# A change to a kernel

A Trainium2 kernel in Tile. Each change is traced through the code before it is run; then its result is given, and at the end why.

## The inputs

From the reference program:

~~~python
D_MODEL = 1024
BATCH = 1
SEQ = 1024
DEPTH = 1
HEAD_DIM = 64
N_HEADS = D_MODEL // HEAD_DIM
N_FOX_HEADS = N_HEADS // 2
N_SB_HEADS = N_HEADS - N_FOX_HEADS
FOX_WIDTH = N_FOX_HEADS * HEAD_DIM
SB_WIDTH = N_SB_HEADS * HEAD_DIM
MIX_WIDTH = FOX_WIDTH + SB_WIDTH
IN_COLS = 3 * FOX_WIDTH + N_FOX_HEADS + 3 * SB_WIDTH
D_FF = ((8 * D_MODEL // 3 + 127) // 128) * 128
CONV_WIDTH = 3
BLOCK_Q = 128
EPS = 1e-6
kernel_name = "hybrid_fox_stickbreaking_convffn"
_drawn_inputs = setup_inputs
def setup_inputs(seed: int = 0) -> dict:
    key = jax.random.key(seed)
    ks = jax.random.split(key, 13)
    f32 = jnp.float32
    x = jax.random.normal(ks[0], (BATCH, SEQ, D_MODEL), f32)
    attn_norm_g = 1.0 + 0.05 * jax.random.normal(ks[1], (DEPTH, D_MODEL), f32)
    w_in = jax.random.normal(ks[2], (DEPTH, D_MODEL, IN_COLS), f32) * D_MODEL ** -0.5
    forget_bias = (jnp.linspace(1.0, 6.0, N_FOX_HEADS, dtype=f32)[None, :]
                   + 0.1 * jax.random.normal(ks[3], (DEPTH, N_FOX_HEADS), f32))
    fox_out_g = 1.0 + 0.05 * jax.random.normal(ks[4], (DEPTH, FOX_WIDTH), f32)
    sb_out_g = 1.0 + 0.05 * jax.random.normal(ks[5], (DEPTH, SB_WIDTH), f32)
    w_out = jax.random.normal(ks[6], (DEPTH, MIX_WIDTH, D_MODEL), f32) * MIX_WIDTH ** -0.5
    ffn_norm_g = 1.0 + 0.05 * jax.random.normal(ks[7], (DEPTH, D_MODEL), f32)
    w_up = jax.random.normal(ks[8], (DEPTH, D_MODEL, 2 * D_FF), f32) * D_MODEL ** -0.5
    conv_w = jax.random.normal(ks[9], (DEPTH, CONV_WIDTH, 2 * D_FF), f32) * CONV_WIDTH ** -0.5
    conv_b = 0.02 * jax.random.normal(ks[10], (DEPTH, 2 * D_FF), f32)
    w_down = jax.random.normal(ks[11], (DEPTH, D_FF, D_MODEL), f32) * D_FF ** -0.5
    final_norm_g = 1.0 + 0.05 * jax.random.normal(ks[12], (D_MODEL,), f32)
    return {"x": x, "attn_norm_g": attn_norm_g, "w_in": w_in, "forget_bias": forget_bias,
            "fox_out_g": fox_out_g, "sb_out_g": sb_out_g, "w_out": w_out,
            "ffn_norm_g": ffn_norm_g, "w_up": w_up, "conv_w": conv_w, "conv_b": conv_b,
            "w_down": w_down, "final_norm_g": final_norm_g}
def setup_inputs(seed=0):
    import zlib
    import numpy as np
    out = dict(_drawn_inputs(seed))
    spreads = {}
    factors = {'conv_b': 5.135}
    for name, (base, spread) in spreads.items():
        noise = np.random.default_rng([zlib.crc32(name.encode()), seed]).standard_normal(out[name].shape)
        drawn = base * np.exp(spread * noise) if base else spread * noise
        out[name] = __import__('jax').numpy.asarray(drawn.astype(out[name].dtype))
    for name, factor in factors.items():
        out[name] = (out[name] * factor).astype(out[name].dtype)
    return out
~~~

## The kernel

This version passes the check below. Parts that the changes do not touch are left out, as marked.

~~~python
from contextlib import ExitStack
from functools import partial
import concourse.bass as bass
import concourse.tile as tile
from concourse import mybir
from concourse.masks import make_identity
from concourse._compat import with_exitstack
F32 = mybir.dt.float32
F32R = mybir.dt.float32r
BF16 = mybir.dt.bfloat16
AF = mybir.ActivationFunctionType
ALU = mybir.AluOpType
PSUM = bass.MemoryType.PSUM
DRAM = bass.MemoryType.DRAM
P = 128
D = 1024
T = 1024
KT = D // P
TB = T // P
NPAIR = 8
NFOX = 4
DFF = 2816
NJ = DFF // P
NPRE = 3
KN = (4, 3, 3)
NCH = len(KN)
PLAIN = 2 * sum(KN)
EPS = 1e-6
NEG = -1.0e30
SCALE = 0.125
CHUNKS = {
# ... lines 32 to 40 left out
C_GA, C_GO, C_GF, C_GL, C_CB, C_CW = 0, 8, 16, 24, 32, 32 + 2 * NJ
NCOL = 32 + 8 * NJ
PORD = ("a11", "s2", "a22", "a12", "s1", "s3", "s4")
PORD_D = ("a11", "a22", "s1", "s2", "a12", "s4", "s3")
ONTO = {"s2": "a11", "s4": "s1", "s3": "a11"}
LO_UP = ("s3", "s1")
LO_FIRST = ("a11", "a22", "a12")
ORDER, ORDER_LAST = (0, 1, 3, 2), (0, 1, 3, 2)
LAG, LEAD, RATE, PAUSE, TRC = 3, 40.0, 1.327, 12.0, 0.67
UA = 3
PARTS = ((0, 512), (512, 256), (768, 256))
NORM_AT = ((1, 3), (2, 3), (3, 0))
ROWS_AT = ((1, 6), (2, 6), (3, 1))
FINISH_AT = ((3, 0), (3, 1), (3, 3))
POOL_ROWS = (1, 3, 5, 7)
def f32(ap):
    return ap.bitcast(F32)
@with_exitstack
def layer(ctx, tc, xT, wqk, wv0, wv, wout, wup, wdn, cols, fbias, yT):
    nc = tc.nc
    act = nc.scalar.activation
    ctx.enter_context(tc.manual_schedule(engines={mybir.EngineType.SP}))
    const = ctx.enter_context(tc.tile_pool(name="const", bufs=1))
    dram = ctx.enter_context(tc.tile_pool(name="dram", bufs=1, space=DRAM))
    wraw = ctx.enter_context(tc.tile_pool(name="wraw", bufs=2, side="right"))
    wspl = ctx.enter_context(tc.tile_pool(name="wspl", bufs=3, side="right"))
    ident = const.tile([P, P], F32, name="ident")
    identb = const.tile([P, P], BF16, name="identb")
    ones = const.tile([P, 1], F32, name="ones")
    mask_f = const.tile([P, P], BF16, name="mask_f")
    mask_s = const.tile([P, P], BF16, name="mask_s")
    def constants():
        make_identity(nc, ident)
        nc.vector.tensor_copy(identb, ident)
        nc.vector.memset(ones, 1.0)
        maskw = stg.tile([P, P], F32, name="maskw", tag="full")
        nc.gpsimd.memset(maskw, 0.0)
        nc.gpsimd.affine_select(maskw, maskw, pattern=[[-1, P]], compare_op=ALU.is_ge,
                                fill=NEG, base=0, channel_multiplier=1)
        nc.vector.tensor_copy(mask_f, maskw)
        nc.gpsimd.affine_select(maskw, maskw, pattern=[[-1, P]], compare_op=ALU.is_ge,
                                fill=NEG, base=-1, channel_multiplier=1)
        nc.vector.tensor_copy(mask_s, maskw)
    warm = const.tile([P, 1], F32, name="warm")
    nc.vector.memset(warm, 0.0)
    act(warm, warm, AF.Square)
    col = const.tile([P, NCOL], F32, name="col")
    nc.scalar.dma_start(col, cols)
    fb = const.tile([P, 8], F32, name="fb")
    nc.scalar.dma_start(fb, fbias.to_broadcast([P, 8]))
    rst = const.tile([P, TB], F32, name="rst")
    rg = [const.tile([P, TB], F32, name=f"rg{g}") for g in range(2)]
    ss = [const.tile([P, TB], F32, name=f"ss{g}") for g in range(2)]
    def gcol(base, k):
        return col[:, base + k:base + k + 1]
    wq = []
    class W:
        def __init__(self, src, n, pieces=4, act=False):
            self.act = act
            self.src, self.n, self.pieces, self.done = src, n, pieces, 0
            self.raw = self.hi = self.lo = None
            self.pool, self.tag, self.own = wspl, "w", False
            self.index = len(wq)
            wq.append(self)
        def dma(self, a=0, b=None):
            if self.raw is None:
                self.raw = wraw.tile([P, 1056], F32, name="wraw")
            elif a == 0:
                return
            b = b or self.n
            nc.sync.dma_start(self.raw[:, a:b], self.src[:, a:b])
        def split(self, upto):
            if self.done == 0 and upto > 0:
                self.dma()
                self.hi = self.pool.tile([P, self.n if self.own else 1056], F32R, name=self.tag + "h")
                self.lo = self.pool.tile([P, self.n if self.own else 1056], F32R, name=self.tag + "l")
            while self.done < upto:
# ... lines 118 to 124 left out
                self.done += 1
        def get(self):
            self.split(self.pieces)
            return self.hi, self.lo
        def ahead(self, frac):
            for d in (1, 2):
                if self.index + d < len(wq):
                    n = wq[self.index + d]
                    n.dma()
                    if d == 1:
                        n.split(min(n.pieces, int(frac * n.pieces + 0.01)))
    def mm3(ps, ah, al, bh, bl, start, stop, more=False):
        nc.tensor.matmul(ps, ah, bh, start=start, stop=False, skip_group_check=more)
        nc.tensor.matmul(ps, ah, bl, start=False, stop=False, skip_group_check=more)
        nc.tensor.matmul(ps, al, bh, start=False, stop=stop, skip_group_check=more)
    small = ctx.enter_context(tc.tile_pool(name="small", bufs=4))
    def rsqrt_mean(out, ssum, n, width):
        v = small.tile([P, TB], F32, name="rs_v")[:, :n]
        s = small.tile([P, TB], F32, name="rs_s")[:, :n]
        nc.vector.tensor_scalar(v, ssum, 1.0 / width, EPS, ALU.mult, ALU.add)
        act(s, v, AF.Sqrt)
        nc.vector.reciprocal(s, s)
        t = small.tile([P, TB], F32, name="rs_t")[:, :n]
        nc.vector.tensor_tensor(t, s, s, ALU.mult)
        nc.vector.tensor_tensor(t, t, v, ALU.mult)
        nc.vector.tensor_scalar(t, t, -0.5, 1.5, ALU.mult, ALU.add)
        nc.vector.tensor_tensor(out, s, t, ALU.mult)
    def col_sums(ps, sq, ntb):
        for tb in range(ntb):
            nc.tensor.matmul(ps[:, tb:tb + 1], sq[:, tb * P:(tb + 1) * P], ones,
                             start=True, stop=True)
    def spread(ps, r, tb0, n):
        for j in range(n):
            nc.tensor.transpose(ps[:, j * P:(j + 1) * P],
                                r[:, tb0 + j:tb0 + j + 1].to_broadcast([P, P]), ident)
    def flat(ap):
        return ap.rearrange("p k c -> p (k c)")
    w_qk, w_v, w_o, w_up = {}, {}, {}, {}
    for p in range(NPAIR):
        if p and p % 2 == 0:
            for kh in range(2):
                w_v[p + kh] = W(flat(wv[p // 2 - 1, kh]), 1024)
# ... lines 167 to 178 left out
    ps_p = ctx.enter_context(tc.tile_pool(name="ps_p", bufs=2, space=PSUM))
    qkd = [dram.tile([2, P, T], F32, name=f"qkd{u}") for u in range(2 * NPAIR)]
    vd = [dram.tile([2, T, 2, P], F32, name=f"vd{j}") for j in range(NPAIR // 2)]
    od = [dram.tile([P, T], F32, name=f"od{p}") for p in range(NPAIR)]
    nfd = dram.tile([8, T], F32, name="nfd")
    x2d = [[dram.tile([P, 512], F32, name=f"x2d{m}_{c}") for c in range(2)] for m in range(KT)]
    x2f = [[dram.tile([P, 512], F32, name=f"x2f{m}_{c}") for c in range(2)] for m in range(KT)]
    td = [[dram.tile([P, 512], F32, name=f"td{p}_{i}") for i in range(7)] for p in range(NJ // 2)]
    xpool = ExitStack()
    xgp = xpool.enter_context(tc.tile_pool(name="xgp", bufs=1, side="right"))
    xh = [xgp.tile([P, T], F32R, name=f"xh{k}") for k in range(KT)]
    xl = [xgp.tile([P, T], F32R, name=f"xl{k}") for k in range(KT)]
    attn = ExitStack()
    stg = ctx.enter_context(tc.tile_pool(name="stg", bufs=2))
    rbc = const.tile([P, T], F32, name="rbc")
    qks = ExitStack()
    vsp = qks.enter_context(tc.tile_pool(name="vsp", bufs=3))
    def evac_qk(u, c, ps, pool=None):
        pool = pool or stg
        full = pool.tile([P, 512], F32, name="full")
        nc.vector.scalar_tensor_tensor(full, ps, SCALE if u % 2 == 0 else 1.0,
                                       rbc[:, c * 512:(c + 1) * 512], op0=ALU.mult, op1=ALU.mult)
        hl = pool.tile([P, 2, 512], F32R, name="hl")
        nc.scalar.copy(hl[:, 0, :], full)
        eng = nc.gpsimd if pool is stg else nc.vector
        eng.tensor_tensor(hl[:, 1, :], full, f32(hl[:, 0, :]), ALU.subtract)
        nc.sync.dma_start(qkd[u][:, :, c * 512:(c + 1) * 512].rearrange("h p t -> p h t"), f32(hl))
    def wslice(t, k, n=P):
        return t[:, k * n:(k + 1) * n]
    def qk_unit(u):
        w = w_qk[u]
        box = {}
        def step(c, k):
            if k == 0:
                box[c] = ps_p.tile([P, 512], F32, name="pj")
            wh, wl = w.get()
            sl = slice(c * 512, (c + 1) * 512)
            mm3(box[c], wslice(wh, k), wslice(wl, k), xh[k][:, sl], xl[k][:, sl],
                k == 0, k == KT - 1)
            w.ahead((c * KT + k + 1) / (2 * KT))
            if k == KT - 1:
                evac_qk(u, c, box[c])
# ... lines 221 to 223 left out
    yf = const.tile([P, TB, 8], F32, name="yf")
    def v_quarter(j):
        n = 264 if j == 0 else 256
        box = {}
        def step(tb, k0):
            if k0 == 0:
                box[tb] = ps_p.tile([P, 512], F32, name="pj")
            ps = box[tb]
            sl = slice(tb * P, (tb + 1) * P)
            for k in range(k0, k0 + 2):
                wh, wl = w_v[2 * j + k // 4].get()
                h = wslice(wh, k % 4, n)
                l = wslice(wl, k % 4, n)
                nc.tensor.matmul(ps[:, :n], xh[k][:, sl], h, start=(k == 0), stop=False)
                nc.tensor.matmul(ps[:, :n], xh[k][:, sl], l, start=False, stop=False)
                nc.tensor.matmul(ps[:, :n], xl[k][:, sl], h, start=False, stop=(k == KT - 1))
            if tb > 0:
                w_v[2 * j + 1].ahead((tb * KT + k0 + 2 - KT) / (TB * KT - KT))
            if k0 < KT - 2:
                return
            vs = vsp.tile([P, 2, 4, 64], F32R, name="vs")
# ... lines 245 to 258 left out
    def forget_gate():
        def t(name):
            return small.tile([P, TB * 8], F32, name=name, bufs=1)
# ... lines 262 to 274 left out
    def forget_scan(pool, nm):
        l = fgt["l"]
        nf = stg.tile([8, T], F32, name="nf", tag="hl")
        for c2 in range(2):
            ps = pool.tile([P, 512], F32, name=nm)
# ... lines 280 to 282 left out
            lt = stg.tile([8, 512], F32, name="lt", tag="full")
# ... lines 284 to 287 left out
    with tc.tile_pool(name="ps_0", bufs=6, space=PSUM) as ps0, \
            tc.tile_pool(name="st0", bufs=4) as st0:
        sqa = st0.tile([P, T], F32, name="sqa", bufs=1)
        psq = {}
        xr = []
        for k in range(KT):
            xr.append(st0.tile([P, T], F32, name=f"xr{k}", bufs=1))
# ... lines 295 to 303 left out
        for k in range(KT):
# ... lines 305 to 312 left out
            else:
                sq = st0.tile([P, T], F32, name="sq", bufs=2)
# ... lines 315 to 319 left out
        for k in range(KT):
            if k == KT - 1:
                pss = ps0.tile([P, 512], F32, name="p0")
                col_sums(pss, sqa, TB)
                rsqrt_mean(rst, pss[:, :TB], TB, D)
            for u in range(2):
                wh, wl = w_qk[u].get()
                for c in range(2):
                    if k == 0:
                        psq[u, c] = ps0.tile([P, 512], F32, name="p0")
# ... lines 330 to 334 left out
        for c in range(2):
            pb = ps0.tile([P, 512], F32, name="p0")
# ... lines 337 to 341 left out
    fp = qks.enter_context(tc.tile_pool(name="fp", bufs=2))
    qkp = qks.enter_context(tc.tile_pool(name="qkp", bufs=2))
    vp = qks.enter_context(tc.tile_pool(name="vp", bufs=2))
    bcp = attn.enter_context(tc.tile_pool(name="bcp", bufs=1))
    ptp = attn.enter_context(tc.tile_pool(name="ptp", bufs=2))
    pp = attn.enter_context(tc.tile_pool(name="pp", bufs=4))
    op = attn.enter_context(tc.tile_pool(name="op", bufs=1))
    ps_s = attn.enter_context(tc.tile_pool(name="ps_s", bufs=3, space=PSUM))
    ps_t = attn.enter_context(tc.tile_pool(name="ps_t", bufs=2, space=PSUM))
    ps_o = attn.enter_context(tc.tile_pool(name="ps_o", bufs=1, space=PSUM))
    NQ = 2
    oacc = bcp.tile([P, T], F32, name="oacc")
    qi = []
    ptl = [[bcp.tile([P, 512], F32R, name=f"pt{n}{i}") for n in "hl"] for i in range(2)]
# ... lines 356 to 362 left out
    def defer(n, f):
        pend.append([n, f])
    def tick():
        run = []
        for e in pend:
            e[0] -= 1
            if e[0] < 0:
                run.append(e)
        for e in run:
            pend.remove(e)
            e[1]()
    def load_head(p, hb):
        while fill["ready"] < p:
            step_fill()
        h0 = hb * 64
        q = qkp.tile([P, T], F32R, name="q")
        kh = qkp.tile([P, T], F32R, name="kh")
        kl = qkp.tile([P, T], F32R, name="kl")
        nc.sync.dma_start(f32(q), qkd[2 * p][:, h0:h0 + 64, :])
        for s, t in enumerate((kh, kl)):
            for r in (0, 64):
                nc.sync.dma_start(f32(t[r:r + 64]), qkd[2 * p + 1][s, h0:h0 + 64, :])
        heads[p, hb] = [q, kh, kl, None, None]
    def load_v(p, hb):
        vt = vp.tile([P, TB, P], F32R, name="vt")
        nc.sync.dma_start(f32(vt), vd[p // 2][p % 2, :, hb, :].rearrange("(b t) c -> t b c", t=P))
        heads[p, hb][3] = vt
        if p < NFOX:
            fbt = fp.tile([P, T + 1], F32, name="fbt")[:, :T]
            hd = 2 * p + hb
            nc.sync.dma_start(fbt, nfd[hd:hd + 1, :].to_broadcast([P, T]))
            heads[p, hb][4] = fbt
        if hb == 0:
            heads["o", p] = op.tile([P, T], F32, name="ot")
    def score(p, hb, i, ws):
# ... lines 398 to 400 left out
        w = pp.tile([P, T], F32, name="w")
        ws[i] = w
        m = None
        if not fox:
            if len(qi) < NQ:
                qi.append(fp.tile([P, T + 1], F32, name="fbt"))
# ... lines 407 to 409 left out
        for c0, cn in CHUNKS[i]:
            s = ps_s.tile([P, 512], F32, name="s")
            qb = q[:, i * P:(i + 1) * P]
            diag = c0 <= i * P < c0 + cn
            nc.tensor.matmul(s[:, :cn], qb, kh[:, c0:c0 + cn], start=True, stop=False)
            nc.tensor.matmul(s[:, :cn], qb, kl[:, c0:c0 + cn], start=False, stop=not diag)
            if diag:
                o = i * P - c0
                nc.tensor.matmul(s[:, o:o + P], identb, mask_f if fox else mask_s,
                                 start=False, stop=True)
            un = min(cn, n - c0)
            if fox:
                m2 = small.tile([P, 1], F32, name="m")
                nc.vector.tensor_tensor_reduce(
                    out=w[:, c0:c0 + un], in0=s[:, :un], in1=fbt[:, c0:c0 + un], scale=-1.0,
                    scalar=3.0e38 if m is None else m, op0=ALU.add, op1=ALU.min, accum_out=m2)
                m = m2
            else:
                act(qt[:, T - n + c0:T - n + c0 + un], s[:, :un], AF.Sigmoid, scale=-1.0)
                act(w[:, c0:c0 + un], s[:, :un], AF.Sigmoid)
        if fox:
            l = small.tile([P, 1], F32, name="l")
            act(w[:, :n], w[:, :n], AF.Exp, scale=-1.0, bias=m, accum_out=l)
            def rest():
                nc.vector.reciprocal(l, l)
                nc.gpsimd.tensor_scalar(w[:, :n], w[:, :n], l, 1.0, ALU.mult, ALU.mult)
        else:
            def rest():
                rev = slice(T - 1, T - n - 1 if n < T else None, -1)
                nc.vector.tensor_tensor_scan(qt[:, rev], qt[:, rev], qt[:, rev], 1.0, ALU.mult, ALU.bypass)
                nc.gpsimd.tensor_tensor(w[:, :n], w[:, :n], qt[:, T - n + 1:T + 1], ALU.mult)
        defer(0, rest)
    def trans(g, mm, ws, box):
        last = mm == g
        z = P if last else 0
        tp = ps_t.tile([P, 512], F32, name="tp")
        for a, kb in enumerate((2 * mm + 1, 2 * mm)):
            for b in range(2):
                if kb > 2 * g + b:
                    continue
                nc.tensor.transpose(tp[:, a * 256 + b * P:a * 256 + (b + 1) * P],
                                    ws[2 * g + b][:, kb * P:(kb + 1) * P], ident)
        if last:
            ph, pl = ptl[count[1] % 2]
            count[1] += 1
        else:
            ph = ptp.tile([P, 512], F32R, name="ph")
            pl = ptp.tile([P, 512], F32R, name="pl")
# ... lines 458 to 460 left out
    def pv(p, hb, g, mm, box):
        vt = heads[p, hb][3]
        if mm == 0:
            box["o"] = ps_o.tile([P, 256], F32, name="o")
        o = box["o"]
        ph, pl = box[mm]
        for a, kb in enumerate((2 * mm + 1, 2 * mm)):
            sl = slice(a * 256, (a + 1) * 256)
            nc.tensor.matmul(o, vt[:, kb, :], ph[:, sl], start=(mm == 0 and a == 0), stop=False)
            nc.tensor.matmul(o, vt[:, kb, :], pl[:, sl], start=False, stop=(mm == g and a == 1))
        if mm == g:
            h0 = hb * 64
            r, r2 = slice(h0, h0 + 64), slice(64 - h0, 128 - h0)
            ot = heads["o", p]
            def fold():
                tm = op.tile([P, 256], F32, name="tm")
                nc.vector.tensor_copy(tm[r], o[r2])
                nc.vector.tensor_tensor(ot[r, g * 256:(g + 1) * 256], o[r], tm[r], ALU.add)
            defer(0, fold)
    def finish(p):
        ot = heads["o", p]
        g = 0 if p < NFOX else 1
        def go():
# ... lines 484 to 490 left out
            sq = pp.tile([P, T], F32, name="osq", tag="w")
# ... lines 492 to 495 left out
            if p == NFOX - 1:
                defer(12, partial(sums, oacc, ps_p, "pj"))
            elif p == NPAIR - 1:
                fill["sums"] = partial(sums, oacc)
        def sums(sq, pool, nm):
            pss = pool.tile([P, 512], F32, name=nm)
            col_sums(pss, sq, TB)
            rsqrt_mean(rg[g], pss[:, :TB], TB, D // 2)
        defer(0, go)
    def attention_stream():
        hs = [(p, hb) for p in range(NPAIR) for hb in range(2)]
        prev = []
        yield 0, partial(load_v, 0, 0)
        for n, (p, hb) in enumerate(hs):
            ws = {}
            order = ORDER_LAST if n == len(hs) - 1 else ORDER
            for gi, g in enumerate(order):
                if gi == 1 and n + 1 < len(hs):
                    yield 0, partial(load_head, *hs[n + 1])
                    yield 0, partial(load_v, *hs[n + 1])
# ... lines 516 to 523 left out
                for mm in range(g + 1):
                    prev.append(pvs[mm])
                    prev += tr[mm + LAG:mm + LAG + 1]
                if n == len(hs) - 1:
                    if gi == 1:
                        prev += [(0, partial(load_og, 4)), (0, partial(load_og, 5))]
# ... lines 530 to 536 left out
    def group_spread(g, dst, pool, nm):
        for c in range(2):
            pb = pool.tile([P, 512], F32, name=nm)
            spread(pb, rg[g], 4 * c, 4)
            nc.scalar.copy(dst[:, c * 512:(c + 1) * 512], pb)
    def load_og(p, last=False):
        if p == NPAIR - 1:
            raw = heads["o", p]
        else:
            raw = stg.tile([P, T], F32, name="oraw", tag="hl")
            nc.sync.dma_start(raw, od[p])
        pool = fill["ogp"] if p < NFOX else fill["ogs"]
        hi = pool.tile([P, T], F32R, name=f"ogh{p}")
        lo = pool.tile([P, T], F32R, name=f"ogl{p}")
        act(hi, raw, AF.Copy, scale=gcol(C_GO, p))
        nc.vector.scalar_tensor_tensor(lo, raw, gcol(C_GO, p), f32(hi), op0=ALU.mult, op1=ALU.subtract)
        fill["og"][p] = (hi, lo)
    def open_out():
        xpool.close()
        fill["ogs"] = osx.enter_context(tc.tile_pool(name="ogs", bufs=1, side="right"))
        fill["ogp"] = ogf.enter_context(tc.tile_pool(name="ogp", bufs=1, side="right"))
        group_spread(0, rbc, ps_p, "pj")
        fill["og"] = {}
        for p in range(4):
            load_og(p)
    def out_step(part, m, c, k, ps):
        og = fill["og"]
        sl = slice(c * 512, (c + 1) * 512)
        w = w_o[part, m // 2]
        wh, wl = w.get()
        kk = (m % 2) * 4 + k
        oh, ol = og[k if part == 0 else 4 + k]
        mm3(ps, wslice(wh, kk), wslice(wl, kk), oh[:, sl], ol[:, sl], k == 0, k == 3)
        return w, sl
    def fox_out():
        box = {}
        def step(m, c, k):
            if c == 0 and k == 0:
                box["x"] = stg.tile([P, T], F32, name="xin", tag="hl")
                nc.sync.dma_start(box["x"], xT[m * P:(m + 1) * P, :])
            if k == 0:
                box["p"] = ps_p.tile([P, 512], F32, name="pj")
            w, sl = out_step(0, m, c, k, box["p"])
            w.ahead(((m % 2) * 8 + c * 4 + k + 1) / 16)
            if k == 3:
                t = stg.tile([P, 512], F32, name="t1", tag="full")
# ... lines 583 to 589 left out
    def fill_stream():
        yield from v_quarter(0)
        yield 0, forget_gate
        for p in range(1, NPAIR):
# ... lines 594 to 596 left out
            if p == 1:
                yield 0, partial(forget_scan, ps_p, "pj")
            yield from qk_unit(2 * p + 1)
            yield 0, partial(fill.__setitem__, "ready", p)
        yield 0, open_out
        yield PAUSE, lambda: None
        yield from fox_out()
    fs = fill_stream()
    tf = ta = 0.0
    def step_fill():
        nonlocal tf
        nxt = next(fs, None)
        if nxt is None:
            return False
        tf += nxt[0]
        nxt[1]()
        return True
    def fill_to(t):
        while tf < t and step_fill():
            pass
    fill_to(10.0)
# ... lines 618 to 627 left out
    for m in range(2):
        box[m] = ps_p.tile([P, 512], F32, name="pj")
    for k in range(4):
        out_step(1, 0, 0, k, box[0])
    w_o[1, 0].ahead(0.5)
    fill["sums"](ps_t, "tp")
    for k in range(4):
        out_step(1, 1, 0, k, box[1])
    w_o[1, 0].ahead(1.0)
    group_spread(1, rbc, ps_s, "s")
    attn.close()
    qks.close()
    ogf.close()
    x2x = ExitStack()
    b1p = ctx.enter_context(tc.tile_pool(name="b1p", bufs=1))
    sp_ = ctx.enter_context(tc.tile_pool(name="sp_", bufs=1))
    x2p = x2x.enter_context(tc.tile_pool(name="x2p", bufs=1))
    ps_u = ctx.enter_context(tc.tile_pool(name="ps_u", bufs=6, space=PSUM))
    def halves(pool, name):
        return [[pool.tile([P, 512], F32R, name=f"{name}{n}{k}") for n in "hl"] for k in range(4)]
    b11, b21 = halves(b1p, "b11"), halves(b1p, "b21")
    x2 = {}
    def load_x2(m, c):
        x2[m, c] = x2p.tile([P, 512], F32, name=f"x2_{m}_{c}")
        nc.sync.dma_start(x2[m, c], x2d[m][c])
    for m in range(4):
        load_x2(m, 0)
    turn = [0]
    def bank():
        turn[0] += 1
        if (turn[0] - 1) % 8 < 6:
            return ps_u.tile([P, 512], F32, name="u")
        return ps_p.tile([P, 512], F32, name="pj")
    def norm_cols(sqs, n):
        pn = bank()
        for tb in range(n):
            for i, sq in enumerate(sqs):
                nc.tensor.matmul(pn[:, tb:tb + 1], sq[:, tb * P:(tb + 1) * P], ones,
                                 start=(i == 0), stop=(i == len(sqs) - 1))
        rr = small.tile([P, TB], F32, name="rr")
        rsqrt_mean(rr[:, :n], pn[:, :n], n, D)
        return rr
    def norm_rows(rr, n, dst):
        pb = bank()
        spread(pb, rr, 0, n)
        nc.scalar.copy(dst, pb[:, :n * P])
    def split(dst, src, eng=None):
        nc.scalar.copy(dst[0], src)
        (eng or nc.vector).tensor_tensor(dst[1], src, f32(dst[0]), ALU.subtract)
    def normed(k, c):
        t = x2[k, c]
        nc.vector.scalar_tensor_tensor(t, t, gcol(C_GF, k), rbc[:, c * 512:(c + 1) * 512],
                                       op0=ALU.mult, op1=ALU.mult)
        return t
    sqs = {}
    for c in range(2):
        sl = slice(c * 512, (c + 1) * 512)
        for m in range(KT):
            if (m, c) not in x2:
                load_x2(m, c)
            if c == 0:
                if m + 4 < KT and (m + 4, 0) not in x2:
                    load_x2(m + 4, 0)
                if m >= 4:
                    for q in (2 * m - 8, 2 * m - 7):
                        load_x2(q, 1)
            if c == 0 and m < 2:
                ps = box[m]
            else:
                ps = bank()
                for k in range(4):
                    w, _ = out_step(1 + c, m, c, k, ps)
                    w.ahead(((m % 2) * 4 + k + 1) / 8)
            t = stg.tile([P, 512], F32, name="t1", tag="full")
# ... lines 702 to 704 left out
            if m == 0:
                if c == 1:
                    rr = norm_cols(sqs[0], 4)
                sqa = x2p.tile([P, 512], F32, name="sqa")
                act(sqa, x2[m, c], AF.Square)
            else:
                sq = stg.tile([P, 512], F32, name="sq", tag="hl")
                act(sq, x2[m, c], AF.Square)
                if m < KT - 1:
                    nc.gpsimd.tensor_tensor(sqa, sqa, sq, ALU.add)
                else:
                    sqs[c] = (sqa, sq)
            if c == 1:
                if m == 1:
                    norm_rows(rr, 4, rbc[:, :512])
                elif m > 1:
                    for k in (m - 2,) if m < 6 else (2 * m - 8, 2 * m - 7):
                        f = normed(k, 0)
                        split(b11[k] if k < 4 else b21[k - 4], f)
    osx.close()
    tp_ = ctx.enter_context(tc.tile_pool(name="tblk", bufs=1, side="right"))
    t2, t4, t1, t3, b22 = (halves(tp_, n) for n in ("t2", "t4", "t1", "t3", "b22"))
    def product(w, o, b, n=4, onto=None):
        ps = onto or bank()
        wh, wl = w
        for k in range(n):
            sl = slice(o + k * P, o + (k + 1) * P)
            mm3(ps, wh[:, sl], wl[:, sl], b[k][0], b[k][1], k == 0 and onto is None, k == n - 1,
                onto is not None)
        return ps
    steps = [("u", j, 4) for j in range(NJ)] + [(c, mp, KN[c]) for c in range(NCH) for mp in range(KT // 2)]
    NS = len(steps)
    st = [dict() for _ in steps]
    def first(j):
        w = w_up[j]
        st[j]["m1"] = product(w.get(), 0, b11)
        w.ahead(0.5)
    def second(j):
        w = w_up[j]
        st[j]["m2"] = product(w.get(), 512, b21)
        w.ahead(1.0)
    first(0)
    rr = norm_cols(sqs[1], 4)
    for q in (3, 7):
        act(x2[q, 1], x2[q, 1], AF.Copy, scale=gcol(C_GF, q))
    norm_rows(rr, 4, rbc[:, 512:])
    first(1)
    first(2)
    stream = [(j, n) for j in range(NS) for n in (PORD if j < NJ else PORD_D)
              if j >= NPRE or n not in ("a11", "a12")]
    made, tiles, plain = {}, {}, {}
    pos = [0]
    def weights(j, half):
        c, i, kn = steps[j]
        if c == "u":
            return flat(wup[2 * i + half])
        o = (sum(KN[:c]) * KT + (2 * i + half) * kn) * 2 * P * P
        return wdn[o:o + 2 * kn * P * P].rearrange("(p c) -> p c", p=P)
    def raws(j):
        if j < NS and "g" not in st[j]:
            for n, half in (("v", 1), ("g", 0)):
                t = wraw.tile([P, 1056], F32, name="wraw")[:, :2 * P * steps[j][2]]
                st[j][n] = t
                nc.sync.dma_start(t, weights(j, half))
        if j == NS:
            for q in range(2):
                plain[q] = wraw.tile([P, 1056], F32, name="wraw")
                o = (PLAIN * KT + 8 * q) * P * P
                nc.sync.dma_start(plain[q][:, :1024],
                                  wdn[o:o + 8 * P * P].rearrange("(p c) -> p c", p=P))
    def sums(j):
        d = st[j]
        w = steps[j][2] * P
        g, v = d["g"], d["v"]
        for n in ("s1", "s2", "s3"):
            d[n] = sp_.tile([P, 512], F32, name=n)[:, :w]
        d["s4"] = d["s2"]
        nc.gpsimd.tensor_tensor(d["s1"], v[:, :w], v[:, w:], ALU.add)
        nc.gpsimd.tensor_tensor(d["s2"], d["s1"], g[:, :w], ALU.subtract)
    def sums2(j):
        d = st[j]
        w = steps[j][2] * P
        g, v = d["g"], d["v"]
        nc.gpsimd.tensor_tensor(d["s3"], g[:, :w], v[:, :w], ALU.subtract)
        nc.gpsimd.tensor_tensor(d["s4"], g[:, w:], d["s2"], ALU.subtract)
    def pair_tile():
        return wspl.tile([P, 1056], F32R, name="wh"), wspl.tile([P, 1056], F32R, name="wl")
    def produce(i):
        j, n = stream[i]
        if i % 2 == 0:
            tiles[i // 2] = pair_tile()
        h, l = tiles[i // 2]
        w = steps[j][2] * P
        o = (i % 2) * 512
        raws(j)
        d = st[j]
        if n[0] == "s" and "s1" not in d:
            sums(j)
        src = {"a11": lambda: d["g"][:, :w], "a12": lambda: d["g"][:, w:],
               "a22": lambda: d["v"][:, w:]}.get(n, lambda: d[n])()
        nc.scalar.copy(h[:, o:o + w], src)
        eng = nc.vector if j > NJ or n in (LO_UP if j < NJ else LO_FIRST) else nc.gpsimd
        eng.tensor_tensor(l[:, o:o + w], src, f32(h[:, o:o + w]), ALU.subtract)
        made[j, n] = ((h, l), o)
        if n == "s2":
            sums2(j)
        if n == ("a12" if j >= NPRE else "a22"):
            raws(j + 1)
    def plain_split(q):
        h, l = pair_tile()
        for o in (0, 512):
            sl = slice(o, o + 512)
            nc.scalar.copy(h[:, sl], plain[q][:, sl])
            (nc.vector if o else nc.gpsimd).tensor_tensor(l[:, sl], plain[q][:, sl], f32(h[:, sl]), ALU.subtract)
        plain[q] = (h, l)
    def ahead_to(i):
        while pos[0] < min(i + 1, len(stream)):
            produce(pos[0])
            pos[0] += 1
    hold, m1, ua = {}, {}, {}
    second(0)
    second(1)
    second(2)
    for j in range(2):
        hold[j] = stg.tile([P, T], F32, name="hold", tag="hl")
        nc.scalar.copy(hold[j][:, :512], st[j]["m1"])
    def hi(dst, src):
        nc.scalar.copy(dst[0], src)
    def lo(dst, src):
        nc.vector.tensor_tensor(dst[1], src, f32(dst[0]), ALU.subtract)
    def c11(j):
        nc.vector.tensor_tensor(hold[j][:, 512:], st[j]["m2"], hold[j][:, :512], ALU.add)
    x4 = {}
    for k in range(4):
# ... lines 839 to 847 left out
        if k == 2:
            x4[k] = x2p.tile([P, 512], F32, name="sqa")
        else:
            x4[k] = stg.tile([P, 512], F32, name="t2f", tag="full")
# ... lines 852 to 880 left out
    upp = up.enter_context(tc.tile_pool(name="upp", bufs=1))
    for j in range(NPRE):
        m1[j] = upp.tile([P, 512], F32, name="m1s", bufs=UA)
        ua[j] = upp.tile([P, T], F32, name="ua", bufs=UA)
# ... lines 885 to 890 left out
    def conv(t, u, us):
        cw = C_CW + 3 * u
        act(t, us, AF.Identity, scale=col[:, cw + 2:cw + 3], bias=gcol(C_CB, u))
        for s, tap in ((1, 1), (2, 0)):
            nc.vector.scalar_tensor_tensor(t[:, s:], us[:, :T - s], col[:, cw + tap:cw + tap + 1],
                                           t[:, s:], op0=ALU.mult, op1=ALU.add)
    idx = 0
    bmat = {"a11": b11, "s2": t2, "a22": t4, "s1": t1, "s3": t3, "a12": b21, "s4": b22}
    kind = {n: i for i, n in enumerate(PORD)}
    tt = nc.vector.tensor_tensor
    buf = {"n": 0}
    def stage(upphase):
        i = buf["n"] % 6
        buf["n"] += 1
        if upphase:
            if i in (0, 1):
                if i == 0:
                    buf["ua"] = upp.tile([P, T], F32, name="ua", bufs=UA)
                return buf["ua"][:, i * 512:(i + 1) * 512]
            if i in (3, 5):
                return upp.tile([P, 512], F32, name="m1s", bufs=UA)
        elif i % 3:
            if i % 3 == 1:
                buf["hl"] = stg.tile([P, T], F32, name="hl", tag="hl")
            return buf["hl"][:, (i % 3 - 1) * 512:(i % 3) * 512]
        return stg.tile([P, 512], F32, name="ffr", tag="full")
    def operand(dst, src, upphase, eng=None):
        raw = stage(upphase)
        nc.sync.dma_start(raw, src)
        split(dst, raw, eng)
    def operands(n, c, upphase):
        for i in range(KN[c]):
            operand(bmat[n][i], td[sum(KN[:c]) + i][kind[n]], upphase,
                    nc.gpsimd if i == 0 else None)
    def save(p, n, t):
        nc.sync.dma_start(td[p][kind[n]], t)
    def combine(p, fe, fo):
        b11_, b12_, b21_, b22_ = fe[:, :512], fe[:, 512:], fo[:, :512], fo[:, 512:]
        save(p, "a11", b11_)
        save(p, "a12", b21_)
        save(p, "s4", b22_)
        x1 = stg.tile([P, 512], F32, name="x1", tag="full")
        tt(x1, b12_, b11_, ALU.subtract)
        save(p, "s1", x1)
        x2_ = stg.tile([P, 512], F32, name="x2", tag="full")
# ... lines 936 to 939 left out
        x4 = stg.tile([P, 512], F32, name="x4", tag="full")
        tt(x4, x2_, b21_, ALU.subtract)
        save(p, "a22", x4)
    prev = None
    for j in range(NJ):
        d = st[j]
        for n in PORD:
            if j < NPRE and n in ("a11", "a12"):
                continue
            ahead_to(idx + 4)
            w, o = made[j, n]
            idx += 1
            ps = product(w, o, bmat[n])
            if n == "a11":
                m1[j] = upp.tile([P, 512], F32, name="m1s", bufs=UA)
                nc.scalar.copy(m1[j], ps)
            elif n == "s2":
                u2 = upp.tile([P, 512], F32, name="u2")
                tt(u2, ps, m1[j], ALU.add)
            elif n == "a22":
                m4 = ps
            elif n == "s1":
                u4 = upp.tile([P, 512], F32, name="u4")
                tt(u4, ps, u2, ALU.add)
                m5 = ps
            elif n == "s3":
                u3 = upp.tile([P, 512], F32, name="u3")
                ub = upp.tile([P, T], F32, name="ub")
# ... lines 968 to 970 left out
            elif n == "a12":
                ua[j] = upp.tile([P, T], F32, name="ua", bufs=UA)
                tt(ua[j][:, :512], ps, m1[j], ALU.add)
            elif n == "s4":
                tt(ua[j][:, 512:], ps, u4, ALU.add)
            if j == NJ - 1:
                operands(n, 0, True)
        tv = upp.tile([P, T], F32, name="tv")
        conv(tv, 2 * j + 1, ub)
        tg = stg.tile([P, T], F32, name="tg", tag="hl")
# ... lines 981 to 983 left out
        if j % 2 == 0:
            prev = tg
        elif j < PLAIN:
            combine(j // 2, prev, tg)
        if j >= PLAIN and j < NJ - 1:
            for c in range(2):
                nc.sync.dma_start(td[j // 2][2 * (j % 2) + c], tg[:, c * 512:(c + 1) * 512])
    up.close()
    buf["n"] = 0
    fin = ctx.enter_context(tc.tile_pool(name="fin", bufs=1))
    y = {}
    for m in range(KT):
        for c in range(2):
            y[m, c] = fin.tile([P, 512], F32, name=f"y{m}_{c}")
    def load_y(mp):
        for m in (2 * mp, 2 * mp + 1):
            for c in range(2):
                nc.sync.dma_start(y[m, c], x2f[m][c])
        if mp == 1:
            for c in range(2):
                nc.sync.dma_start(td[-1][2 + c], tg[:, c * 512:(c + 1) * 512])
    spare = [t[n] for n in range(KN[1], 4) for t in (b11, t2, t4, b21, t1, t3)]
    rest = {}
    for s in range(NJ, NS):
        c, mp, kn = steps[s]
        ev, od_ = 2 * mp, 2 * mp + 1
        on = {}
        for n in PORD_D:
            ahead_to(idx + 4)
            if s == NS - 1 and n == PORD_D[3]:
                plain_split(0)
            if s == NS - 1 and n == PORD_D[-1]:
                plain_split(1)
            w, o = made[s, n]
            idx += 1
            ps = on[n] = product(w, o, bmat[n], kn, on.get(ONTO.get(n)))
            if c == 0 and n == PORD_D[0]:
                if mp == 0:
                    load_y(0)
                elif mp < KT // 2 - 1:
                    load_y(mp + 1)
            if c == 0 and mp == 0 and n == PORD_D[3]:
                load_y(1)
            if n in ("a11", "a12"):
                tt(y[ev, 0], ps, y[ev, 0], ALU.add)
            elif n == "a22":
                tt(y[od_, 0], y[od_, 0], ps, ALU.subtract)
            elif n in ("s2", "s4"):
                tt(y[ev, 1], ps, y[ev, 1], ALU.add)
            else:
                tt(y[od_, 1], ps, y[od_, 1], ALU.add)
                if n == "s3":
                    tt(y[od_, 0], ps, y[od_, 0], ALU.add)
            if mp == KT // 2 - 1 and c < NCH - 1:
                operands(n, c + 1, False)
            if c == 1 and mp == 1 and kind[n] < 4:
                i = kind[n]
                rest[i // 2, i % 2] = spare[i]
                operand(spare[i], td[-1][i], False)
    sqp, rrs = {}, {}
    def norm_part(i):
        rrs[i] = norm_cols(sqp[i], PARTS[i][1] // P)
    def rows_part(i):
        norm_rows(rrs[i], PARTS[i][1] // P, rbc[:, PARTS[i][0]:sum(PARTS[i])])
    def finish_part(i):
        t0, tn = PARTS[i]
        rb = rbc[:, t0:t0 + tn]
        h, o = t0 // 512, t0 % 512
        for m in range(KT):
            t = y[m, h][:, o:o + tn]
            if m in POOL_ROWS:
                nc.gpsimd.tensor_tensor(t, t, rb, ALU.mult)
            else:
                nc.vector.scalar_tensor_tensor(t, t, gcol(C_GL, m), rb, op0=ALU.mult, op1=ALU.mult)
            eng = nc.scalar if i == len(PARTS) - 1 and m % 2 == 0 else nc.sync
            eng.dma_start(yT[m * P:(m + 1) * P, t0:t0 + tn], t)
    def events(i, m):
        for places, f in ((NORM_AT, norm_part), (ROWS_AT, rows_part), (FINISH_AT, finish_part)):
            for q, at in enumerate(places):
                if at == (i, m):
                    f(q)
    for i, (t0, tn) in enumerate(PARTS):
        h, o = t0 // 512, t0 % 512
        sqa = sp_.tile([P, 512], F32, name=f"s{i % 2 + 1}")[:, :tn]
        for m in range(KT):
            events(i, m)
            ps = bank()[:, :tn]
            wh, wl = plain[m // 4]
            for r in range(2):
# ... lines 1073 to 1077 left out
            sq = stg.tile([P, T], F32, name="sq", tag="hl")[:, :tn]
# ... lines 1079 to 1084 left out
    for m in range(4):
        events(len(PARTS), m)
_INS = ["xT", "wqk", "wv0", "wv", "wout", "wup", "wdn", "cols", "fbias"]
_OUTS = [((D, T), "float32")]
def _layout(x, attn_norm_g, w_in, forget_bias, fox_out_g, sb_out_g, w_out,
            ffn_norm_g, w_up, conv_w, conv_b, w_down, final_norm_g):
    import numpy as np
    w_in, w_out, w_up, w_down = (np.asarray(a)[0] for a in (w_in, w_out, w_up, w_down))
    sb = 3 * 512 + 8
    def unit(w, c0, n=P, k0=0, kn=KT):
        return w[k0 * P:(k0 + kn) * P, c0:c0 + n].reshape(kn, P, n).transpose(1, 0, 2)
    wqk = []
    for p in range(NPAIR):
        b = p * P if p < NFOX else sb + (p - NFOX) * P
        wqk += [unit(w_in, b), unit(w_in, b + 512)]
    vc = [1024, 1280, sb + 1024, sb + 1280]
    wf = np.concatenate([w_in[:, 1024:1280], w_in[:, 1536:1544]], axis=1)
    wv0 = np.stack([unit(wf, 0, 264, 4 * kh, 4) for kh in range(2)])
    wv = np.stack([np.stack([unit(w_in, vc[j], 256, 4 * kh, 4) for kh in range(2)]) for j in (1, 2, 3)])
    wo = w_out.reshape(2, 4, P, 4, 2, P).transpose(0, 3, 2, 4, 1, 5).reshape(2, 4, P, 1024)
    wup = []
    for j in range(NJ):
        wup += [unit(w_up, j * P), unit(w_up, DFF + j * P)]
    wd = w_down.reshape(NJ, P, KT, P)
    wdn, k0 = [], 0
    for kn in KN:
        q = wd[k0:k0 + 2 * kn].reshape(kn, 2, P, KT, P).transpose(3, 2, 1, 0, 4)
        wdn.append(q.reshape(-1))
        k0 += 2 * kn
    wdn.append(wd[PLAIN:].reshape(2, P, 2, 4, P).transpose(2, 1, 3, 0, 4).reshape(-1))
    def cols(v):
        return np.asarray(v).reshape(-1, P).T
    def gv(v):
        return np.asarray(v).reshape(2, NJ, P).transpose(2, 1, 0)
    cw = np.stack([gv(conv_w[0][t]) for t in range(3)], axis=-1)
    c = np.concatenate([cols(attn_norm_g[0]), cols(fox_out_g[0]), cols(sb_out_g[0]),
                        cols(ffn_norm_g[0]), cols(final_norm_g),
                        gv(conv_b[0]).reshape(P, -1), cw.reshape(P, -1)], axis=1)
    return {"xT": np.asarray(x)[0].T, "wqk": np.stack(wqk), "wv0": wv0, "wv": wv, "wout": wo,
            "wup": np.stack(wup), "wdn": np.concatenate(wdn), "cols": c,
            "fbias": np.asarray(forget_bias)}
def kernel(**inputs):
    import numpy as _np
    import concourse.bacc as _bacc
    import concourse.tile as _tile
    from concourse import mybir as _mybir
    from concourse.bass_utils import run_bass_kernel_spmd as _run
    laid = _layout(**{k: _np.asarray(v) for k, v in inputs.items()})
    nc = _bacc.Bacc("TRN2", target_bir_lowering=False, num_devices=1)
    arrays, args = {}, []
    for name in _INS:
        a = _np.ascontiguousarray(laid[name])
        arrays[f"in_{name}_dram"] = a
        args.append(nc.dram_tensor(f"in_{name}_dram", a.shape, _mybir.dt.from_np(a.dtype), kind="ExternalInput").ap())
    for i, (shape, dtype) in enumerate(_OUTS):
        dt = _mybir.dt.from_np(_np.dtype(dtype))
        args.append(nc.dram_tensor(f"out_{i}_dram", shape, dt, kind="ExternalOutput").ap())
    with _tile.TileContext(nc) as tc:
        layer(tc, *args)
    r = _run(nc, [arrays], core_ids=[0])
    y = r.results[0]["out_0_dram"]
    return _np.ascontiguousarray(_np.asarray(y).T)[None]
~~~

## The check

Each version is built for the chip and then run in the instruction-level simulator with its race detector on. The run must end, and the outputs must be finite and agree with the reference within bounds. A version can fail by a data race, a semaphore race, a deadlock, NaN or inf, wrong values, a read of memory that it has not written, or a refusal by the build. The simulator fills memory that was never written with NaN and refuses most reads of bytes that still belong to an earlier tile. Tile gives a tile its slot at its first write; tiles of one tag take their slots in the order in which the code first writes them, while other ready work may be reordered; a deadlock over slots is found when the kernel is built.

## Change 1, to the kernel above

~~~diff
--- before.py
+++ after.py
@@ -62,7 +62,7 @@
     ctx.enter_context(tc.manual_schedule(engines={mybir.EngineType.SP}))
     const = ctx.enter_context(tc.tile_pool(name="const", bufs=1))
     dram = ctx.enter_context(tc.tile_pool(name="dram", bufs=1, space=DRAM))
-    wraw = ctx.enter_context(tc.tile_pool(name="wraw", bufs=2, side="right"))
+    wraw = ctx.enter_context(tc.tile_pool(name="wraw", bufs=4, side="right"))
     wspl = ctx.enter_context(tc.tile_pool(name="wspl", bufs=3, side="right"))
     ident = const.tile([P, P], F32, name="ident")
     identb = const.tile([P, P], BF16, name="identb")
@@ -640,7 +640,7 @@
     ogf.close()
     x2x = ExitStack()
     b1p = ctx.enter_context(tc.tile_pool(name="b1p", bufs=1))
-    sp_ = ctx.enter_context(tc.tile_pool(name="sp_", bufs=1))
+    sp_ = ctx.enter_context(tc.tile_pool(name="sp_", bufs=2))
     x2p = x2x.enter_context(tc.tile_pool(name="x2p", bufs=1))
     ps_u = ctx.enter_context(tc.tile_pool(name="ps_u", bufs=6, space=PSUM))
     def halves(pool, name):
@@ -724,8 +724,8 @@
     osx.close()
     tp_ = ctx.enter_context(tc.tile_pool(name="tblk", bufs=1, side="right"))
     t2, t4, t1, t3, b22 = (halves(tp_, n) for n in ("t2", "t4", "t1", "t3", "b22"))
-    def product(w, o, b, n=4, onto=None):
-        ps = onto or bank()
+    def product(w, o, b, n=4, onto=None, pool=None):
+        ps = onto or (pool.tile([P, 512], F32, name="u" if pool is ps_u else "pj") if pool else bank())
         wh, wl = w
         for k in range(n):
             sl = slice(o + k * P, o + (k + 1) * P)
@@ -750,8 +750,16 @@
     norm_rows(rr, 4, rbc[:, 512:])
     first(1)
     first(2)
-    stream = [(j, n) for j in range(NS) for n in (PORD if j < NJ else PORD_D)
+    units = [(j,) for j in range(NJ)] + [(j, j + 1) for j in range(NJ, NS, 2)]
+    stream = [(j, n) for q in units for n in (PORD if q[0] < NJ else PORD_D) for j in q
               if j >= NPRE or n not in ("a11", "a12")]
+    follow = {}
+    for q, r in zip(units, units[1:] + [(NS,)]):
+        if len(q) == len(r):
+            follow.update({j: (i,) for j, i in zip(q, r)})
+        else:
+            follow.update({j: () for j in q})
+            follow[q[-1]] = r
     made, tiles, plain = {}, {}, {}
     pos = [0]
     def weights(j, half):
@@ -809,7 +817,8 @@
         if n == "s2":
             sums2(j)
         if n == ("a12" if j >= NPRE else "a22"):
-            raws(j + 1)
+            for q in follow[j]:
+                raws(q)
     def plain_split(q):
         h, l = pair_tile()
         for o in (0, 512):
@@ -1004,26 +1013,22 @@
                 nc.sync.dma_start(td[-1][2 + c], tg[:, c * 512:(c + 1) * 512])
     spare = [t[n] for n in range(KN[1], 4) for t in (b11, t2, t4, b21, t1, t3)]
     rest = {}
-    for s in range(NJ, NS):
-        c, mp, kn = steps[s]
-        ev, od_ = 2 * mp, 2 * mp + 1
+    for unit in units[NJ:]:
+        c, _, kn = steps[unit[0]]
+        last = steps[unit[-1]][1] == KT // 2 - 1
         on = {}
-        for n in PORD_D:
+        for at, (n, s) in enumerate((n, s) for n in PORD_D for s in unit):
+            mp = steps[s][1]
+            ev, od_ = 2 * mp, 2 * mp + 1
             ahead_to(idx + 4)
-            if s == NS - 1 and n == PORD_D[3]:
-                plain_split(0)
-            if s == NS - 1 and n == PORD_D[-1]:
-                plain_split(1)
+            if s >= NS - 2 and at in (10, 12):
+                plain_split(at // 2 - 5)
             w, o = made[s, n]
             idx += 1
-            ps = on[n] = product(w, o, bmat[n], kn, on.get(ONTO.get(n)))
-            if c == 0 and n == PORD_D[0]:
-                if mp == 0:
-                    load_y(0)
-                elif mp < KT // 2 - 1:
-                    load_y(mp + 1)
-            if c == 0 and mp == 0 and n == PORD_D[3]:
-                load_y(1)
+            ps = on[s, n] = product(w, o, bmat[n], kn, on.get((s, ONTO.get(n))),
+                                    pool=ps_p if n in ("a22", "a12") else ps_u)
+            if c == 0 and unit[0] == NJ and at in (0, 1, 6, 10):
+                load_y((0, 1, 6, 10).index(at))
             if n in ("a11", "a12"):
                 tt(y[ev, 0], ps, y[ev, 0], ALU.add)
             elif n == "a22":
@@ -1034,9 +1039,11 @@
                 tt(y[od_, 1], ps, y[od_, 1], ALU.add)
                 if n == "s3":
                     tt(y[od_, 0], ps, y[od_, 0], ALU.add)
-            if mp == KT // 2 - 1 and c < NCH - 1:
+            if s != unit[-1]:
+                continue
+            if last and c < NCH - 1:
                 operands(n, c + 1, False)
-            if c == 1 and mp == 1 and kind[n] < 4:
+            if c == 1 and not last and kind[n] < 4:
                 i = kind[n]
                 rest[i // 2, i % 2] = spare[i]
                 operand(spare[i], td[-1][i], False)
@@ -1130,7 +1137,8 @@
     from concourse import mybir as _mybir
     from concourse.bass_utils import run_bass_kernel_spmd as _run
     laid = _layout(**{k: _np.asarray(v) for k, v in inputs.items()})
-    nc = _bacc.Bacc("TRN2", target_bir_lowering=False, num_devices=1)
+    nc = _bacc.Bacc("TRN2", target_bir_lowering=False, num_devices=1,
+                    dynamic_dma_scratch_size=1024)
     arrays, args = {}, []
     for name in _INS:
         a = _np.ascontiguousarray(laid[name])
~~~

### Trace

1. Hunks in order.
 - `wraw` goes from 2 to 4 slots of [128, 1056] F32.
 - `sp_` goes from 1 to 2 slots for tags s1, s2, s3.
 - `product` gains `pool`, choosing a PSUM tile "u" or "pj" instead of `bank()`.
 - `stream` is rebuilt from `units`, pairing the down-projection steps; `follow` maps each step to its prefetches.
 - `produce` calls `raws` over `follow[j]`.
 - The down loop runs per pair: `on` is keyed by `(s, n)`, and `load_y`, `plain_split` and `operands` move.
 - `Bacc` gets `dynamic_dma_scratch_size=1024`.

2. Space. Two more `wraw` slots are 2 × 1056 × 4 = 8448 B per partition. One more slot for three [128, 512] F32 tags is 3 × 2048 = 6144 B. Growth is at most 14592 B. The Trainium skill gives the descriptor scratch as 16 KiB per partition; if the argument is its size in bytes, 16384 − 1024 = 15360 B come free, 768 B more than the growth. That reading of the argument is not stated on the page. The scratch serves DMAs from the GpSimd queue, and every `dma_start` printed is on `nc.sync` or `nc.scalar`. The absolute total cannot be formed from the lines shown.

3. Unit arithmetic. NJ = 22 and NS = 22 + 3·4 = 34. `units` holds 22 singles, then (22,23), (24,25), … (32,33). Four steps per c make two pairs, so no pair crosses a c and `kn` from `unit[0]` holds for both. Stream length is 22·7 − 6 + 84 = 232; the down part begins at index 148. Production nests `for n ... for j in q`, consumption `for n in PORD_D for s in unit`: the same order, so `made[s, n]` exists when read.

4. `follow`. Singles give j → (j+1,). For (21,) against (22,23), the lengths differ: `follow[21] = ()`, then `follow[q[-1]] = r` makes it (22,23). Pairs give 22 → (24,), 23 → (25,). The last gives 32 → () and 33 → (34,), so `raws(NS)` runs once.

5. Can a `wraw` tile be first written before its slot's old tile is finished in code order? At `a12` of 21 (index 144, produced at idx 140), v22, g22 take the slots of 20, and v23, g23 those of 21. The raw readers of 21 are `a11`, `sums`, `sums2` (run at `s2`), `a22`, and `a12` itself, which reads before the `raws` call. Middle: `a12` of 22 is index 156; v24, g24 need two slots, and v22, g22 have no reader after that same `a12`, as PORD_D puts s1 and s2 earlier. Then 25 needs two more, and 23 has no reader after its own `a12`. Last: `plain[0]`, `plain[1]` need two slots, and the tiles of 32, whose `a12` came one entry before, have no reader left. SP's fixed order never waits on code issued later.

6. `sp_` tiles. In a pair, `s1`(22) triggers `sums(22)` and `s1`(23) triggers `sums(23)`: two live sets, two slots. `d["s4"] = d["s2"]` is rewritten by `sums2` at the end of producing `s2`, after both reads of s2. `s1`(24) comes after `s4`(22) and `s3`(23) in the stream, so the old set is finished. The tail's `sqa` uses s1, s2, s1; the added slot only loosens this.

7. `wspl` has 3 slots. Before consuming an even idx, production reaches idx+4, so tiles idx/2, +1 and +2 are live: exactly three. The end is tighter: last pair starts at 218. At `at` = 10, idx is 228; tiles 114 and 115 are live and `plain_split(0)` takes the third, tile 113 having ended at idx 227. At `at` = 12, idx is 230: 115, plain 0 and plain 1 fit, since 114 ended at 229. `at // 2 - 5` gives 0 and 1. `plain[0]` was loaded with stream entry 227, produced at idx 223, before the split reads it.

8. PSUM. `a11` and `s1` open "u" tiles, two each per pair: four live of six. `a22` and `a12` open "pj" tiles; both a22 banks are read by `tt` before the a12 pair opens them, so two suffice. s2 and s3 go onto `on[s, "a11"]`, s4 onto `on[s, "s1"]`; where `ONTO.get(n)` is None the key is absent and a fresh bank opens. Does interleaving two open groups erase a sum? The Trainium skill says `first_mm` clears bits only over the output's bank and quadrants; the two steps use different bank tiles, so s2(22) still adds after a11(23) has started. Names "u" and "pj" match the old tags, and the bank total stays eight.

9. `turn` no longer advances here, so the tail starts `bank()` elsewhere in its 6-and-2 cycle. Slot assignment, not the count, protects the banks, and the printed tail users are short-lived.

10. `y`. `load_y(0)` runs at `at` 0 before the first `tt` on y[0,·] and y[1,·]; `load_y(1)` at `at` 1, with s = 23 and mp = 1, before y[2,·] and y[3,·]. `load_y(2)` and `load_y(3)` at 6 and 10 precede pair (24,25). The save of `tg` into `td[-1]` still rides on `load_y(1)`, long before `operand(spare[i], td[-1][i])`.

11. `operands`. With `s != unit[-1]` skipped, `bmat[n]` is overwritten only after both steps multiplied it. `last` holds for (24,25), (28,29), (32,33); c < 2 excludes the last. `rest` fires for (26,27) on kinds 0 to 3, when index-3 tiles are idle as kn is 3. The `stage` sequence is 21 calls, then 4, then 21, as before. Lines of `stage` are all that matters here and they are printed.

12. Names. `q` and `r` set by the `follow` loop are shadowed by locals or parameters in the later printed functions. The lines left out at 1073–1077 can use `plain` and `rest`, whose keys are unchanged.

13. Weighing. No fault follows. The riskiest access is the early refill of `wraw` for a pair, closed by `if n == ("a12" if j >= NPRE else "a22"):` standing after the last raw read; the three-slot `wspl` end is closed by tile 113 ending at idx 227. The residual risk is the space margin, resting on the scratch size. The forecast is that the check passes.

Verdict before the run: it passes the check (chance of passing: 87 in 100).

### Result

The version passed the check. It also gave the right result on a Trainium2 chip.

## Why change 1 passed

A near version read memory that it had not written, or went out of bounds:

~~~text
RuntimeError: Attempt to read data for sbuf tensor y2_0_11277 (id: 1584) accessed memory that's potentially conflicting with
  - ua_11244 (line 917, id: 1575)
~~~

From that version to this one:

~~~diff
--- before.py
+++ after.py
@@ -1028,6 +1028,6 @@
             ps = on[s, n] = product(w, o, bmat[n], kn, on.get((s, ONTO.get(n))),
                                     pool=ps_p if n in ("a22", "a12") else ps_u)
-            if c == 0 and unit[0] == NJ and at in (0, 2, 6, 10):
-                load_y(at // 3)
+            if c == 0 and unit[0] == NJ and at in (0, 1, 6, 10):
+                load_y((0, 1, 6, 10).index(at))
             if n in ("a11", "a12"):
                 tt(y[ev, 0], ps, y[ev, 0], ALU.add)
~~~

The likeliest break was the first load of `y` once the down steps run in pairs. `enumerate((n, s) for n in PORD_D for s in unit)` makes `at` 0 the `a11` of step 22 and `at` 1 the `a11` of step 23. There `mp` is 1, so `tt(y[ev, 0], ps, y[ev, 0], ALU.add)` reads `y[2, 0]` at `at` 1. The rule, from the code and the message: a tile must be written before it is read. `load_y((0, 1, 6, 10).index(at))` keeps it. It issues `load_y(1)` at `at` 1 before that `tt`, and loads 2 and 3 at 6 and 10, before unit (24, 25).

The near version ran `load_y(at // 3)` at 0, 2, 6, 10, giving 0, 0, 2, 3. `load_y(1)` never ran, so `y[2, 0]` was unwritten when read. The message names `y2_0` over bytes of `ua`, a tile of the closed `upp` pool. Moving `load_y(1)` to `at` 2 would still be after the read at `at` 1 (not run). The skipped call also held the `td[-1][2 + c]` save that `operand(spare[i], td[-1][i], False)` reads later; the near run stopped on `y2_0`.

The trace in hindsight. Step 10 decided it: `load_y(1)` at `at` 1 with s = 23 and mp = 1, before the `tt` on `y[2, 0]`; it also tracked the `td[-1]` save. One claim of step 9 is false: the old down loop called `bank()` four times a step, so 48 times over its 12 steps, and 48 is a multiple of 8, so the tail starts at the same place in the 6-and-2 cycle as before. Nothing in the forecast hung on it. The recount agrees: stream 232, down part from 148, last pair from 218, `plain_split` at 228 and 230, growth 14592 B against 15360 B.

Step 2 rested on a guess about `dynamic_dma_scratch_size` and left the total unformed. The result settles that the kernel fits, though not why. Step 13 named the `wraw` refill as riskiest, while the near run shows `load_y` as a place that did break.

To carry over. When loop steps are interleaved into pairs, work out the argument and position of each moved first-load call for every trip, and check that each tile is loaded before the first member of the pair that reads it.
